# A change to a kernel

A Trainium2 kernel in raw Bass. Each change is traced through the code before it is run; then its result is given, and at the end why.

## The inputs

From the reference program:

~~~python
D_MODEL = 1024
BATCH = 1
SEQ = 256
DEPTH = 2
CTX_LEN = 256
GRID_W = 64
EPS = 1e-6
N_MOD = 6
HEAD_DIM = 64
ATTN_WIDTH = D_MODEL // 2
N_HEADS = ATTN_WIDTH // HEAD_DIM
N_KV_HEADS = 2
Q_PER_KV = N_HEADS // N_KV_HEADS
ROPE_THETA = 10000.0
ATTN_BLOCK = 128
SSD_WIDTH = D_MODEL - ATTN_WIDTH
SSD_HEAD_DIM = 64
SSD_HEADS = SSD_WIDTH // SSD_HEAD_DIM
SSD_GROUPS = 2
HEADS_PER_GROUP = SSD_HEADS // SSD_GROUPS
D_STATE = 128
CONV_WIDTH = 5
SSD_CHUNK = 128
D_FF = -(-8 * D_MODEL // (3 * 256)) * 256
Q_DIM = N_HEADS * HEAD_DIM
KV_DIM = N_KV_HEADS * HEAD_DIM
BC_DIM = SSD_GROUPS * D_STATE
XBC_DIM = SSD_WIDTH + 2 * BC_DIM
IN_DIM = Q_DIM + 2 * KV_DIM + SSD_WIDTH + XBC_DIM + SSD_HEADS
IN_SPLITS = (Q_DIM, Q_DIM + KV_DIM, Q_DIM + 2 * KV_DIM, Q_DIM + 2 * KV_DIM + SSD_WIDTH,
             Q_DIM + 2 * KV_DIM + SSD_WIDTH + XBC_DIM)
N_HEADS_2 = D_MODEL // HEAD_DIM
N_KV_HEADS_2 = 4
GROUP = N_HEADS_2 // N_KV_HEADS_2
RMS_EPS = 1e-6
NEG_INF = -1e30
def setup_inputs(seed=0):
    out = dict(first_inputs(seed))
    for name, value in second_inputs(seed + 1).items():
        if name != "x":
            out[name + "_2"] = value
    return out
def setup_inputs(seed=0):
    import zlib
    import numpy as np
    out = dict(_drawn_inputs(seed))
    spreads = {}
    factors = {'q_norm': 8.0,
     'k_norm': 8.0,
     'conv_b': 3.399,
     'd_skip': 2.742,
     'attn_gain_2': 3.714,
     'b_ada_2': 3.697,
     'kv_gain_2': 8.0,
     'b_kv_ada_2': 8.0,
     'cmp_pe_k_2': 5.642}
    for name, (base, spread) in spreads.items():
        noise = np.random.default_rng([zlib.crc32(name.encode()), seed]).standard_normal(out[name].shape)
        drawn = base * np.exp(spread * noise) if base else spread * noise
        out[name] = jnp.asarray(drawn.astype(out[name].dtype))
    for name, factor in factors.items():
        out[name] = (out[name] * factor).astype(out[name].dtype)
    return out
~~~

## The kernel

This version passes the check below. Parts that the changes do not touch are left out, as marked.

~~~python
import math
import numpy as np
import concourse.bass as bass
from concourse import mybir
# ... lines 5 to 10 stand in the diff
P = 128
D = 1024
KD = D // P
T = 256
NT = T // P
EPS = 1e-6
NEG = -1e30
TAKEN = -3e38
HD = 64
LAT, CTX = 0, 1
# ... lines 21 to 25 left out
FCOL = 256
NEXP = 8
# ... lines 28 to 31 left out
class Engine:
    def __init__(self, nc, engine, name):
        self.e, self.sem, self.n, self.met = engine, nc.alloc_semaphore(name), 0, {}
    def now(self):
        return (self.sem, self.n)
    def wait(self, *marks):
        for sem, value in marks:
            if value > self.met.get(sem.name, 0):
                self.e.wait_ge(sem, value)
                self.met[sem.name] = value
    def op(self, f, *a, after=(), **k):
        self.wait(*after, self.now())
        return self.free(f, *a, **k)
    def free(self, f, *a, **k):
        f(*a, **k).then_inc(self.sem, 1)
        self.n += 1
        return self.now()
class Slot:
    def __init__(self, nc, name, ap):
        self.ap, self.sem, self.n, self.reader = ap, nc.alloc_semaphore(name), 0, None
def bc(ap, axis, n):
    shape = list(ap.shape)
    return ap.unsqueeze(axis).broadcast_to(shape[:axis] + [n] + shape[axis:])
def constants():
    p = np.arange(P)
    tri = (p[:, None] <= p[None, :]).astype(np.float32)
    c = {"ident": np.eye(P, dtype=np.float32), "ones": np.ones((P, P), np.float32)}
    c["tri"] = np.stack([tri, tri.T], 1)
    c["trineg"] = np.where(c["tri"] > 0, 0.0, NEG).astype(np.float32)
    pos = np.arange(T)
    fr = (np.float32(ROPE_THETA) ** (-np.arange(16, dtype=np.float32) / np.float32(16))).astype(np.float32)
    ang = np.concatenate([(pos // 64).astype(np.float32)[:, None] * fr, (pos % 64).astype(np.float32)[:, None] * fr], 1)
    cos, sin = np.cos(ang.astype(np.float64)), np.sin(ang.astype(np.float64))
    tab = np.stack([np.concatenate([cos, cos], 1), np.concatenate([-sin, sin], 1)], 1)
    c["axial"] = tab.reshape(NT, P, 2, HD).transpose(1, 0, 2, 3).astype(np.float32)
    inv = np.float32(1.0) / (np.float32(ROPE_THETA) ** (np.arange(0, HD, 2, dtype=np.float32) / np.float32(HD)))
    c["inv"] = np.broadcast_to(inv.astype(np.float32), (P, 32)).copy()
    key = np.arange(T)
    tok = (np.arange(NT)[None, :] * P + p[:, None])
    c["causal"] = np.where(key[None, None, :] <= tok[:, :, None], 0.0, NEG).astype(np.float32)
    end = np.arange(NCMP) * CMPS + CMPL - 1
    ok = end[None, None, :] <= tok[:, :, None]
    c["cmpmask"] = np.stack([np.where(ok, 0.0, NEG), ok], 2).astype(np.float32)
    c["iota"] = np.broadcast_to(np.arange(P, dtype=np.float32), (P, P)).copy()
    sel = np.zeros((2, 2, P), np.float32)
    sel[0, 0], sel[1, 1] = 1.0, 1.0
    c["sel"] = sel
    return c
def build(nc, i, out):
    sp = Engine(nc, nc.sync, "s_sp")
    pe = Engine(nc, nc.tensor, "s_pe")
    ve = Engine(nc, nc.vector, "s_ve")
    ac = Engine(nc, nc.scalar, "s_ac")
    po = Engine(nc, nc.gpsimd, "s_po")
# ... lines 86 to 104 stand in the diff
    const = {}
    s_par = nc.alloc_semaphore("s_par")
    par = [0]
    def param(dst, src):
        nc.scalar.dma_start(dst, src).then_inc(s_par, 16)
        par[0] += 16
    for name, arr in constants().items():
        flat = arr.reshape(arr.shape[0], -1)
        buf = sb("c_" + name, list(flat.shape))
        param(buf[:], nc.inline_tensor(flat, name="k_" + name).ap())
        const[name] = buf
# ... lines 116 to 122 left out
    ccol = sb("ccol", [P, 3, KD])
    cs = sb("cs", [P, KD, 4])
    gcol = sb("gcol", [P, 9, KD])
    for n, name in enumerate(["c", "c_ctx", "c_2"]):
        src = i[name] if name == "c_ctx" else i[name][0]
        param(ccol[:, n, :], src.rearrange("(p k) -> p k", k=KD))
    gains = [("norm_mix_pre", 0), ("norm_mix_pre", 1), ("norm_ffn_pre", 0), ("norm_ffn_pre", 1),
             ("attn_gain_2", 0), ("attn_gain_2", 1), ("ffn_gain_2", 0), ("ffn_gain_2", 1), ("kv_gain_2", None)]
    for n, (name, l) in enumerate(gains):
        src = i[name] if l is None else i[name][l]
        param(gcol[:, n, :], src.rearrange("(p k) -> p k", k=KD))
    qkn = sb("qkn", [P, 2, 2, HD])
    dtp = sb("dtp", [P, 2, 3, 2, 8])
    ssdn = sb("ssdn", [P, 512])
    for l in range(2):
# ... lines 138 to 143 left out
        taps = (xn, tmp)[l]
        param(taps[0:5, :], i["conv_w"][l])
        param(taps[5:6, :], i["conv_b"][l:l + 1])
    posi = sb("posi", [P, NT], I32)
    with nc.allow_non_contiguous_dma(reason="256 positions"):
        param(posi[:], i["positions_2"][0].rearrange("(t p) -> p t", p=P))
    wr = sb("wr", [P, KD, NEXP])
    param(wr[:], i["moe_w_router_2"][0].rearrange("(p k) e -> p k e", k=KD))
    w2 = sb("w2", [P, 2, 2, HD])
    pe16 = sb("pe16", [16, 2, P])
# ... lines 154 to 156 left out
    for s, name in ((LAT, "x"), (CTX, "ctx")):
        param(x[:, s], i[name][0].rearrange("(t p) d -> p t d", p=P))
    convp = sb("convp", [P, 2, KD, 6])
    col = sb("col", [P, 2, 3, 2, KD])
    st = sb("st", [P, 64])
    rope2 = sb("rope2", [P, NT, 2, HD])
# ... lines 163 to 169 left out
    def bank_for_pe(b):
        pe.wait(*bank_free[b])
        return psum[:, b, :]
    def read_by(b, *marks):
        bank_free[b] = list(marks)
    def load_rows(*pairs):
        ac.wait(ve.now(), ac.now())
        for dst, src in pairs:
            nc.scalar.dma_start(dst, src).then_inc(s_row, 16)
# ... lines 179 to 185 left out
    for l in range(2):
        bk = bank_for_pe(l)
        for k in range(KD):
            pe.free(t.transpose, bk[:, 6 * k:6 * k + 6], (xn, tmp)[l][0:6, k * P:(k + 1) * P], ident[0:6, 0:6])
        ve.op(v.tensor_copy, convp[:, l], bk[:, 0:48].rearrange("p (k j) -> p k j", j=6), after=[pe.now()])
        read_by(l, ve.now())
    pe2 = sb("pe2", [P, 2, 16])
# ... lines 193 to 197 left out
    tw = work[:, 0:512].rearrange("p (n t f) -> p n t f", n=8, t=NT)
    ang, kk, r, rc, m = (tw[:, n] for n in range(5))
    c1, c2 = 6.28125, float(np.float32(0.0019350052))
# ... lines 201 to 225 left out
    def fetch(slot, *pairs):
        if slot.reader:
            sp.wait(slot.reader)
        for dst, src in pairs:
            nc.sync.dma_start(dst, src).then_inc(slot.sem, 16)
            slot.n += 16
        return (slot.sem, slot.n)
# ... lines 233 to 243 left out
    def fetch_half(n):
# ... lines 245 to 250 left out
        nc.sync.dma_start(slot.ap[:].rearrange("p (k n) -> p k n", k=4),
                          wv[:, 4 * (n % 2):4 * (n % 2) + 4, j * 512:(j + 1) * 512]).then_inc(slot.sem, 16)
# ... lines 253 to 273 left out
    def modulations():
        load_bias(0)
        for q, ((name, w, b, nt, first, m), j) in enumerate(mod_tiles):
            u = q % NSTAGE
            rows_ = stage[0:m, u * 512:(u + 1) * 512]
            for half in range(2):
                n = 2 * q + half
                look_ahead(n + 1 if allow_ahead[0] else n)
                if half == 0:
# ... lines 283 to 286 left out
                for k in range(4):
                    if k == 0:
                        pe.wait((slot.sem, slot.n))
                        if half == 0:
                            pe.wait(*bank_free[7])
                    mm = t.matmul(psum[0:m, 7, :], cs[:, 4 * half + k, first:first + m], slot.ap[:, k * 512:(k + 1) * 512],
                                  start=(half == 0 and k == 0), stop=(half == 1 and k == 3))
                    if k == 3:
                        mm.then_inc(pe.sem, 1)
                        pe.n += 1
                        slot.reader = pe.now()
                        if half == 1:
                            summed = ve.op(v.tensor_tensor, rows_, rows_, psum[0:m, 7, :], ALU.add,
# ... lines 300 to 306 left out
    def fill(n):
        for _ in range(n):
# ... lines 309 to 320 left out
    def load_columns(job, m, *parts):
# ... lines 322 to 324 left out
        for which, blk, gain in parts:
            for s in range(m):
                for c, row in ((1, blk), (0, blk + 1)):
                    nc.gpsimd.dma_start(col[:, s, which, c, :], row_of[job][s, row * D:(row + 1) * D].rearrange(
                        "(p k) -> p k", k=KD)).then_inc(s_col, 16)
                    cols_n[0] += 16
        for which, blk, gain in parts:
            for s in range(m):
                c0 = col[:, s, which, 0, :]
                ve.op(v.scalar_tensor_tensor, c0, c0, 1.0, gcol[:, gain, :], ALU.add, ALU.mult, after=[(s_col, cols_n[0])])
# ... lines 335 to 338 left out
    def next_gate(u):
        if grow_of and len([1 for x_ in asked if x_[1] == u]) == 0:
# ... lines 341 to 344 left out
            nc.gpsimd.dma_start(grow[:, u, :], row_of[job][s, blk * D:(blk + 1) * D].partition_broadcast(P)).then_inc(s_grow[u], 16)
# ... lines 346 to 348 left out
    def take_gate():
        _, u = asked[0]
        return grow[:, u, :], (s_grow[u], grow_n[u])
    def gate_read():
        _, u = asked.pop(0)
        grow_free[u] = ve.now()
        next_gate(u)
    def rstd(dst, n, width):
        m_ = st[:, 48:48 + width]
        ve.op(v.tensor_scalar, m_, dst, 1.0 / n, EPS, ALU.mult, ALU.add, after=[ac.now()])
        ac.op(a.activation, dst, m_, ACT.Sqrt, after=[ve.now()])
        ve.op(v.reciprocal, dst, dst, after=[ac.now()])
        ve.op(v.tensor_tensor, m_, m_, dst, ALU.mult)
        ve.op(v.tensor_tensor, m_, m_, dst, ALU.mult)
        ve.op(v.tensor_scalar, m_, m_, -0.5, 1.5, ALU.mult, ALU.add)
        ve.op(v.tensor_tensor, dst, dst, m_, ALU.mult)
# ... lines 365 to 373 stand in the diff
                pe.wait(ac.now())
                for k in range(4):
                    pe.free(t.transpose, bk[:, k * P:(k + 1) * P], xn[:, 4 * half + k:D:KD], ident[:])
                for k in range(4):
                    kk_ = 4 * half + k
                    ve.op(v.tensor_scalar, XT[:, kk_, tt * P:(tt + 1) * P], bk[:, k * P:(k + 1) * P],
                          col[:, s, which, 0, kk_:kk_ + 1], col[:, s, which, 1, kk_:kk_ + 1],
                          ALU.mult, ALU.add, after=[pe.now()])
                read_by(half, ve.now())
    def cat_T():
        for tt in range(NT):
            for half in range(2):
                b = 4 + half
                bk = bank_for_pe(b)
                pe.wait(ve.now(), ac.now())
                for k in range(4):
                    pe.free(t.transpose, bk[:, k * P:(k + 1) * P], cat[:, tt, 4 * half + k:D:KD], ident[:])
                ve.op(v.tensor_copy, XT[:, 4 * half:4 * half + 4, tt * P:(tt + 1) * P],
                      bk.rearrange("p (k q) -> p k q", k=4), after=[pe.now()])
                read_by(b, ve.now())
    def product(w, c0, c1, sink, banks):
        wv = w.rearrange("(p k) n -> p k n", k=KD)
        nb = 0
        for c in range(c0, c1, 512):
            n = min(512, c1 - c)
            slot = w_slot()
            tile = slot.ap[:, 0:KD * n].rearrange("p (k n) -> p k n", k=KD)
            pe.wait(fetch(slot, (tile, wv[:, :, c:c + n])))
            pe.wait(ve.now())
            for tt in range(NT):
# ... lines 404 to 406 left out
                for k in range(KD):
                    mm = t.matmul(bk[:, 0:n], XT[:, k, tt * P:(tt + 1) * P], tile[:, k, :],
                                  start=(k == 0), stop=(k == KD - 1))
                mm.then_inc(pe.sem, 1)
# ... lines 411 to 413 left out
    def keep_in(buf):
        def sink(tt, c, n, b):
            if tt == 0:
                ac.op(a.activation, buf[:, tt, c:c + n], psum[:, b, 0:n], ACT.Copy, after=[pe.now()])
                read_by(b, ac.now())
            else:
                ve.op(v.tensor_copy, buf[:, tt, c:c + n], psum[:, b, 0:n], after=[pe.now()])
                read_by(b, ve.now())
        return sink
    def add_normed(s, n):
        g, there = take_gate()
        ve.op(v.tensor_tensor, g, g, prow[:, n, :], ALU.mult, after=[(s_row, rows[0]), there])
# ... lines 426 to 452 stand in the diff
    hb = work[:, 512:1024].rearrange("p (t n) -> p t n", t=NT)
    hT = work[:, 1024:2048].rearrange("p (a k q) -> p a k q", a=2, k=2)
    moe_y = cat[:]
    def hold(engine, sem, value):
        if not isinstance(value, int) or value > 0:
            engine.wait_ge(sem, value)
    def open_slots():
        settle()
        ws, ds = [w_slots[(ring["w"] + u) % 2] for u in range(2)], [d_slots[(ring["d"] + u) % 2] for u in range(2)]
        for s in ws + ds:
            if s.reader:
                sp.wait(s.reader)
        return ws, ds
    def close_slots(ws, ds, total):
        ring["w"] += total
        ring["d"] += total
        for u in range(2):
            steps_u = (total + 1 - u) // 2
            ws[u].n += 32 * steps_u
# ... lines 472 to 482 stand in the diff
            return (i_ - u) * (per // 2) + (n0[u] + per)
# ... lines 484 to 499 stand in the diff
            a.activation(sg[:, tt, :], psum[:, 4 + tt, 0:FCOL], ACT.Silu).then_inc(fs["silu"], 1)
        def hidden(i_, tt):
            hold(v, fs["silu"], value("silu", 2, i_, tt + 1))
            hold(v, fs["tr"], value("tr", 2, i_, tt - 1))
            v.tensor_tensor(hb[:, tt, :], sg[:, tt, :], psum[:, 4 + tt, FCOL:512], ALU.mult).then_inc(fs["h"], 1)
        def turn(i_, u, tt):
            hold(t, fs["h"], value("h", 2, i_, tt + 1))
            hold(t, fs["ev"], value("ev", 2, i_, tt - 1))
            for k in range(2):
                mm = t.transpose(psum[:, 6 + tt, k * P:(k + 1) * P], hb[:, tt, k:FCOL:2], ident[:])
# ... lines 510 to 554 stand in the diff
        gv = [w.rearrange("(p k) n -> p k n", k=KD) for w in (wg, wu)]
        dv = wd.rearrange("(i p k) n -> p i k n", p=P, k=2)
        ffn(FDENSE // FCOL, lambda c, i_: gv[c][:, :, bass.ds(i_ * FCOL, FCOL)],
            lambda i_: dv[:, bass.ds(i_, 1)].rearrange("p i k n -> p (i k) n"))
    def heads_T(src, tt, heads, dst, offset):
        for h0 in range(0, heads, 4):
            n = min(4, heads - h0)
            b = 4 + (h0 // 4) % 2
            bk = bank_for_pe(b)
            pe.wait(ve.now(), ac.now())
            for h in range(n):
                pe.free(t.transpose, bk[0:HD, h * P:(h + 1) * P], src[:, (h0 + h) * HD:(h0 + h + 1) * HD], ident[:])
            ac.op(a.activation, dst[0:HD, h0:h0 + n, offset + tt * P:offset + (tt + 1) * P],
                  bk[0:HD, 0:n * P].rearrange("p (h q) -> p h q", h=n), ACT.Copy, after=[pe.now()])
            read_by(b, ac.now())
    def rope(src, heads, cos, sin):
        d = src.rearrange("p (h f) -> p h f", f=HD)
        o = tmp[:, 0:heads * HD].rearrange("p (h f) -> p h f", f=HD)
# ... lines 573 to 575 left out
        ve.op(v.tensor_tensor, d, d, o, ALU.add)
    Pm = work[:, 0:1536].rearrange("p (a n) -> p a n", a=3)
    PT = work[:, 1536:2560].rearrange("p (a n) -> p a n", a=2)
    msum = st[:, 16:40]
    def attention(heads, per_kv, qT, kT, keys, vals, bias, finish):
# ... lines 581 to 585 left out
        def scores(u):
            tt, h = units[u]
            nk, buf = keys(tt), u % 3
            sbank = (0, 1, 6)[buf]
# ... lines 590 to 592 left out
            mx = msum[:, buf:buf + 1]
            sm = msum[:, 3 + 8 * ((u // 8) % 2) + u % 8:][:, 0:1]
            p_ = Pm[:, buf, 0:nk]
            free = [turned[u - 3]] if u >= 3 else []
            if bias is None:
                ve.op(v.tensor_reduce, mx, bk[:, 0:nk], AX, ALU.max, after=[qk] + ([exp_of[u - 3]] if u >= 3 else []))
                m_ = ve.op(v.tensor_scalar, mx, mx, -0.125, None, ALU.mult)
                exp_of[u] = ac.op(a.activation, p_, bk[:, 0:nk], ACT.Exp, bias=mx, scale=0.125, accum_out=sm,
                                  after=[m_] + free + ([outs[u // 8 - 2]] if u // 8 >= 2 else []))
                read_by(sbank, exp_of[u])
            else:
                m_ = ve.op(v.scalar_tensor_tensor, p_, bk[:, 0:nk], 0.125, bias(tt)[:, 0:nk], ALU.mult, ALU.add,
# ... lines 605 to 607 left out
                exp_of[u] = ac.op(a.activation, p_, p_, ACT.Exp, bias=mx, scale=1.0, accum_out=sm,
# ... lines 609 to 618 left out
        def values(u):
# ... lines 620 to 624 left out
            for b in range(nk // P):
                mm = t.matmul(o[:, (h % 8) * HD:(h % 8 + 1) * HD], PT[:, par_, b * P:(b + 1) * P],
                              vals(h // per_kv, b), start=(b == 0), stop=(b == nk // P - 1))
            mm.then_inc(pe.sem, 1)
# ... lines 629 to 643 left out
    def into_cat(tt, h0, o, inv):
        ve.op(v.tensor_tensor, cat[:, tt, h0 * HD:(h0 + 8) * HD].rearrange("p (h f) -> p h f", f=HD),
              o, bc(inv, 2, HD), ALU.mult)
    proj = wide[:, 0:NT * IN1].rearrange("p (t n) -> p t n", t=NT)
    off = [0]
    def cut(n):
        off[0] += n
        return arena[:, off[0] - n:off[0]]
# ... lines 652 to 666 left out
    def ssd(l, s, with_y):
# ... lines 668 to 685 left out
        for tt in range(NT):
# ... lines 687 to 702 left out
        ac.op(a.activation, e_, e_, ACT.Exp, after=[ve.now()])
        ve.op(v.tensor_scalar, u_, e_, 1.0, None, ALU.add, after=[ac.now()])
        ac.op(a.activation, ln, u_, ACT.Ln, after=[ve.now()])
        ve.op(v.tensor_scalar, u_, u_, 1.0, None, ALU.subtract, after=[ac.now()])
# ... lines 707 to 725 left out
        for d in range(2):
            for n, tt in enumerate((0, 1) if d == 0 else (1, 0)):
                fresh = s == CTX and n == 0
                last = s == LAT and n == 1
# ... lines 730 to 742 left out
                xh = xtok[:, tt, :].rearrange("p (h f) -> p h f", f=HD)
# ... lines 744 to 796 left out
        if with_y:
            for tt in range(NT):
# ... lines 799 to 804 left out
                ss = st[:, tt:tt + 1]
# ... lines 806 to 808 left out
    def mixer_in(l, s):
        normed_T(s, 0)
        product(i["w_in"][l], 0, IN1, keep_in(proj), [0, 1, 2, 3])
        for tt in range(NT):
# ... lines 813 to 816 left out
            ss = st[:, 0:10]
# ... lines 818 to 871 left out
    for tt in range(NT):
# ... lines 873 to 881 left out
    for tt in range(NT):
# ... lines 883 to 899 left out
        for _ in range(TOPK // 8):
# ... lines 901 to 934 left out
    for tt in range(NT):
# ... lines 936 to 940 left out
    for n in range(2):
        for tt in range(NT):
# ... lines 943 to 950 left out
            lo = 1 if tt == 0 else 0
            ve.op(v.tensor_copy, win[HD:P, :, tt * P + lo - 1:(tt + 1) * P - 1], b3[HD:P, :, lo:P])
            read_by(2, ve.now())
        for c in range(16):
            ve.op(v.tensor_scalar, xw[:, c], win[:, :, 2 * c:2 * c + CMPS * (NCMP - 1) + 1:CMPS], pe2[:, n, c:c + 1], None,
                  ALU.add)
# ... lines 957 to 986 left out
    normed_T(LAT, 0)
    product(i["b_w_q_2"][0], 0, IN3, keep_in(projq), [0, 1, 2, 3])
    for tt in range(NT):
        rope(projq[:, tt, 0:1024], 16, rope2[:, tt, 0, :], rope2[:, tt, 1, :])
        heads_T(projq[:, tt, 0:1024], tt, 16, qT2, 0)
    ac.op(a.activation, gcf, projq[:, :, 1024:IN3], ACT.Exp, scale=-1.0, after=[ve.now()])
    ve.op(v.tensor_scalar, gcf, gcf, 1.0, None, ALU.add, after=[ac.now()])
    ve.op(v.reciprocal, gcf, gcf)
    for tt in range(NT):
# ... lines 996 to 1001 left out
        ve.op(v.tensor_scalar, pc, s3, 0.125, None, ALU.mult, after=[pe.now()])
        read_by(0, ve.now())
        ve.op(v.tensor_tensor, pc, pc, bc(cmpmask[:, tt, 0, :], 1, 16), ALU.add)
        ve.op(v.tensor_reduce, cmx[:, 0:16], pc, AX, ALU.max)
        ve.op(v.tensor_tensor, pc, pc, bc(cmx[:, 0:16], 2, NCMP), ALU.subtract)
        ac.op(a.activation, pc, pc, ACT.Exp, after=[ve.now()])
        ve.op(v.tensor_reduce, cmx[:, 16:32], pc, AX, ALU.add, after=[ac.now()])
# ... lines 1009 to 1028 left out
    def add_branch(branch):
        def finish(tt, h0, o, inv):
            ve.op(v.tensor_tensor, inv, inv, gcf[:, tt, 3 * h0 + branch:3 * h0 + branch + 22:3], ALU.mult)
            th = tmp[:, 0:512].rearrange("p (h f) -> p h f", f=HD)
            ve.op(v.tensor_tensor, th, o, bc(inv, 2, HD), ALU.mult)
            dst = cat[:, tt, h0 * HD:(h0 + 8) * HD]
            ve.op(v.tensor_tensor, dst, dst, tmp[:, 0:512], ALU.add)
# ... lines 1036 to 1039 left out
    project_out(i["b_w_out_2"][0])
    add_gated(acc_tile)
    normed_T(LAT, 1)
    load_rows((prow[:, 0, :], i["final_gain_2"].partition_broadcast(P)))
    off[0] = 0
    utok = cut(2 * D).rearrange("p (t n) -> p t n", t=NT)
    XTe = cut(D).rearrange("p (k q) -> p k q", k=KD)
    onehot = cut(256).rearrange("p (t q) -> p t q", t=NT)
# ... lines 1048 to 1053 stand in the diff
    top, topf, one, cnt = (cut(8) for _ in range(4))
    topi, full = sb("topi", [P, 8], U32), sb("full", [P, 1], I32)
    ve.op(v.memset, gate, 0.0)
    ve.op(v.memset, slot_of, -1.0)
    ve.op(v.memset, moe_y, 0.0)
    iota8, iotas = const["iota"][:, 0:8], const["iota"][:]
    for tt in range(NT):
        bk = bank_for_pe(4)
        pe.wait(ve.now())
        for k in range(KD):
            pe.free(t.matmul, bk[:, 0:NEXP], XT[:, k, tt * P:(tt + 1) * P], wr[:, k, :], start=(k == 0), stop=(k == KD - 1))
        ve.op(v.tensor_copy, one, bk[:, 0:NEXP], after=[pe.now()])
# ... lines 1066 to 1069 left out
        ve.op(v.tensor_tensor, top[:, 2:3], top[:, 1:2], top[:, 0:1], ALU.subtract)
        ac.op(a.activation, top[:, 3:4], top[:, 2:3], ACT.Exp, after=[ve.now()])
        ve.op(v.tensor_scalar, top[:, 4:5], top[:, 3:4], 1.0, None, ALU.add, after=[ac.now()])
# ... lines 1073 to 1077 left out
        ve.op(v.tensor_tensor, g8, g8, one, ALU.add)
        ve.op(v.tensor_scalar, m8_, iota8, topf[:, 0:1], None, ALU.is_equal)
        ve.op(v.tensor_scalar, one, iota8, topf[:, 1:2], None, ALU.is_equal)
        ve.op(v.tensor_tensor, m8_, m8_, one, ALU.add)
# ... lines 1082 to 1092 left out
    ve.op(v.tensor_scalar, slot_of[:, 0, :, 0:8], slot_of[:, 0, :, 0:8], 1.0, None, ALU.subtract)
    ve.op(v.tensor_scalar, slot_of[:, 1, :, 0:8], slot_of[:, 0, :, 0:8], float(P), None, ALU.subtract)
    ve.op(v.tensor_scalar, full[:], cnt[:, 0:1], float(P), None, ALU.is_gt)
    for tt in range(NT):
        for half in range(2):
            bk = bank_for_pe(5)
            for k in range(4):
                pe.free(t.transpose, bk[:, k * P:(k + 1) * P], XT[:, 4 * half + k, tt * P:(tt + 1) * P], ident[:])
            ve.op(v.tensor_copy, utok[:, tt, half * 512:(half + 1) * 512], bk, after=[pe.now()])
            read_by(5, ve.now())
# ... lines 1103 to 1109 stand in the diff
    s_start = nc.alloc_semaphore("s_start")
    nc.gpsimd.drain().then_inc(s_start, 1)
    for e_ in (pe, ve, ac):
        e_.wait((s_start, 1))
    meet()
# ... lines 1115 to 1123 stand in the diff
            def of(name, per, plus):
                return e * per + (base[name] + plus)
            def landed(n0, per, u, i_):
                return (e * steps + i_) * (per // 2) + (n0[u] + per - u * (per // 2))
# ... lines 1128 to 1146 stand in the diff
                a.wait_ge(fs["gu"], at("gu", i_, 1))
                a.wait_ge(fs["h"], at("h", i_, -1))
                a.activation(sg1[:, u, :], psum[:, 2 + u, 0:FCOL], ACT.Silu).then_inc(fs["silu"], 1)
            def hidden(i_, u):
                v.wait_ge(fs["silu"], at("silu", i_, 1))
                v.wait_ge(fs["tr"], at("tr", i_, -1))
                v.tensor_tensor(hb1[:, u, :], sg1[:, u, :], psum[:, 2 + u, FCOL:512], ALU.mult).then_inc(fs["h"], 1)
            def turn(i_, u):
                t.wait_ge(fs["h"], at("h", i_, 1))
                t.wait_ge(fs["ev"], at("ev", i_, -1))
                for k in range(2):
                    mm = t.transpose(psum[:, 4 + u, k * P:(k + 1) * P], hb1[:, u, k:FCOL:2], ident[:])
# ... lines 1159 to 1193 stand in the diff
                                      ALU.is_equal, ALU.mult)
            ins.then_inc(fs["gated"], 1)
            t.wait_ge(fs["gated"], of("gated", 1, 1))
            t.wait_ge(fs["xte"], of("xte", 2, 4))
            for tt in range(NT):
                mm = t.transpose(psum[:, 6, tt * P:(tt + 1) * P], gated[:, tt, :], ident[:])
            mm.then_inc(fs["scat_t"], 1)
            v.wait_ge(fs["scat_t"], of("scat_t", 1, 1))
            v.wait_ge(fs["back"], of("back", 4, 0))
            v.tensor_copy(scat, psum[:, 6, 0:256].rearrange("p (t q) -> p t q", t=NT)).then_inc(fs["scat"], 1)
            downs(steps - 1, 1, stop=True)
            a.wait_ge(fs["dn"], at("dn", steps, 0))
            a.wait_ge(fs["back"], of("back", 4, 0))
            for h in range(2):
                a.activation(yexp[:, h * 512:(h + 1) * 512], psum[:, h, :], ACT.Copy).then_inc(fs["yexp"], 1)
            t.wait_ge(fs["scat"], of("scat", 1, 1))
            for q in range(4):
                h, tt = q // 2, q % 2
                t.wait_ge(fs["yexp"], of("yexp", 2, h + 1))
                if q >= 2:
                    t.wait_ge(fs["ysum"], of("ysum", 4, q - 1))
                t.matmul(psum[:, 6 + tt, :], scat[:, tt, :], yexp[:, h * 512:(h + 1) * 512],
                         start=True, stop=True).then_inc(fs["back"], 1)
                v.wait_ge(fs["back"], of("back", 4, q + 1))
                v.wait_ge(fs["ysum"], of("ysum", 4, 0))
                y = moe_y[:, tt, h * 512:(h + 1) * 512]
                v.tensor_tensor(y, y, psum[:, 6 + tt, :], ALU.add).then_inc(fs["ysum"], 1)
        def gather(e, of):
            v.wait_ge(fs["xsum"], of("xsum", 2, 2))
            for tt in range(NT):
                ins = v.tensor_scalar(onehot[:, tt, :], iotas, slot_of[:, c, tt, bass.ds(e, 1)], None, ALU.is_equal)
            ins.then_inc(fs["onehot"], 1)
            t.wait_ge(fs["onehot"], of("onehot", 1, 2))
            t.wait_ge(fs["ysum"], of("ysum", 4, 0))
            for half in range(2):
                for k in range(4):
                    kk_ = 4 * half + k
                    for tt in range(NT):
                        mm = t.matmul(psum[:, 6 + half, k * P:(k + 1) * P], utok[:, tt, kk_ * P:(kk_ + 1) * P],
                                      onehot[:, tt, :], start=(tt == 0), stop=(tt == NT - 1))
                mm.then_inc(fs["xsum"], 1)
                a.wait_ge(fs["xsum"], of("xsum", 2, 3 + half))
                a.activation(XTe[:, 4 * half:4 * half + 4, :], psum[:, 6 + half, :].rearrange("p (k q) -> p k q", k=4),
                             ACT.Copy).then_inc(fs["xte"], 1)
        gather(0, lambda name, per, plus: base[name] + plus - (per if name != "ysum" else 0))
# ... lines 1239 to 1246 stand in the diff
        close_slots(ws, ds, total)
        for e_ in (nc.tensor, nc.vector, nc.scalar):
            e_.wait_ge(fs["ysum"], fn["ysum"])
            e_.wait_ge(fs["xte"], fn["xte"])
    moe(0)
    for e_ in (nc.tensor, nc.vector, nc.scalar, nc.sync, nc.gpsimd):
        e_.wait_ge(ve.sem, ve.n)
    overfull = nc.values_load(full[0:1, 0:1], min_val=0, max_val=1)
    with nc.If(overfull > 0):
        moe(1)
    add_gated(lambda tt: moe_y[:, tt, :])
    s_out = nc.alloc_semaphore("s_out")
# ... lines 1259 to 1265 stand in the diff
        nc.sync.wait_ge(ve.sem, ve.n)
        nc.sync.dma_start(ov[:, tt, :], cat[:, tt, :]).then_inc(s_out, 16)
    nc.sync.wait_ge(s_out, 16 * NT)
NAMES = ["x", "c", "ctx", "c_ctx", "w_mod", "b_mod", "norm_mix_pre", "norm_mix_post", "norm_ffn_pre",
         "norm_ffn_post", "w_in", "q_norm", "k_norm", "conv_w", "conv_b", "dt_bias_fwd", "dt_bias_bwd",
         "a_log_fwd", "a_log_bwd", "d_skip", "ssd_norm", "w_out", "w_gate", "w_up", "w_down", "c_2",
         "positions_2", "attn_gain_2", "ffn_gain_2", "w_ada_2", "b_ada_2", "a_w_in_2", "a_w_out_2",
# ... lines 1273 to 1276 left out
def kernel(**inputs):
# ... lines 1278 to 1283 left out
    for name in NAMES:
        a = _np.ascontiguousarray(inputs[name])
        arrays["in_" + name] = a
        args[name] = nc.dram_tensor("in_" + name, a.shape, _mybir.dt.from_np(a.dtype), kind="ExternalInput").ap()
    out = nc.dram_tensor("out", (1, T, D), F32, kind="ExternalOutput").ap()
# ... lines 1289 to 1291 left out
~~~

## The check

Each version is built for the chip and then run in the instruction-level simulator with its race detector on. The run must end, and the outputs must be finite and agree with the reference within bounds. A version can fail by a data race, a semaphore race, a deadlock, NaN or inf, wrong values, a read of memory that it has not written, or a refusal by the build. The simulator fills memory that was never written with NaN and refuses most reads of bytes that still belong to an earlier tile. The race detector takes semaphore waits and drains, with what follows from them, as order. Queue order serves between TensorE's matmuls and transposes, except in the row-tile case below; on another engine it does not order a compute instruction's write after an earlier compute instruction's read, whatever the distance. It also counts as data races, when nothing orders them, two engines on one PSUM bank and 32-partition quadrant, reads included; two matmuls from different row tiles of one tiling mode into one bank and quadrant; and two Pool instructions in which different Q7 cores both read or both write the same 16 partitions, the cores being counted from each operand's start partition. A wait on an engine's compute instruction covers its earlier compute instructions. Most reads of SBUF or PSUM bytes last written under another tensor's name are refused, padding included.

## Change 1, to the kernel above

~~~diff
--- before.py
+++ after.py
@@ -5,6 +5,8 @@
 F32 = mybir.dt.float32
 I32 = mybir.dt.int32
 U32 = mybir.dt.uint32
+F32R = mybir.dt.float32r
+HIGH = 0xFFFFF000
 ALU = mybir.AluOpType
 ACT = mybir.ActivationFunctionType
 AX = mybir.AxisListType.X
@@ -86,19 +88,27 @@
     v, a, t = nc.vector, nc.scalar, nc.tensor
     def sb(name, shape, dt=F32):
         return nc.alloc_sbuf_tensor(name, shape, dt)
+    views = {}
+    def sb_r(name, shape):
+        buf = sb(name, shape)
+        start = nc.sbuf_base - 4 * int(np.prod(shape[1:]))
+        views[buf.name] = nc.alloc_sbuf_tensor_at(name + "_r", shape, F32R, offset=start)
+        return buf
+    def one_pass(ap):
+        return bass.AP(tensor=views[ap.tensor.name], offset=ap.offset, ap=ap.ap)
     x = sb("x", [P, 2, NT, D])
-    wide = sb("wide", [P, 5216])
-    XT = sb("XT", [P, KD, T])
-    cat = sb("cat", [P, NT, D])
+    wide = sb_r("wide", [P, 5216])
+    XT = sb_r("XT", [P, KD, T])
+    cat = sb_r("cat", [P, NT, D])
     stage = sb("stage", [2, 3 * 512])
     grow = sb("grow", [P, 2, D])
     prow = sb("prow", [P, 2, D])
-    xn = sb("xn", [P, D])
-    tmp = sb("tmp", [P, D])
-    arena = sb("arena", [P, 11904])
-    work = sb("work", [P, 3072])
-    w_slots = [Slot(nc, f"s_w{s}", sb(f"wslot{s}", [P, 4096])) for s in range(2)]
-    d_slots = [Slot(nc, f"s_d{s}", sb(f"dslot{s}", [P, 2048])) for s in range(2)]
+    scratch = sb_r("scratch", [P, 2 * D])
+    xn, tmp = scratch[:, 0:D], scratch[:, D:2 * D]
+    arena = sb_r("arena", [P, 11904])
+    work = sb_r("work", [P, 3072])
+    w_slots = [Slot(nc, f"s_w{s}", sb_r(f"wslot{s}", [P, 4096])) for s in range(2)]
+    d_slots = [Slot(nc, f"s_d{s}", sb_r(f"dslot{s}", [P, 2048])) for s in range(2)]
     ring = {"w": 0, "d": 0}
     psum = nc.alloc_psum_tensor("psum", [P, 8, 512], F32)
     bank_free = [[] for _ in range(8)]
@@ -365,9 +375,9 @@
     def normed_T(s, which):
         for tt in range(NT):
             ss = st[:, tt:tt + 1]
-            ac.op(a.activation, xn[:], x[:, s, tt, :], ACT.Square, accum_out=ss, after=[ve.now(), pe.now()])
+            ac.op(a.activation, xn, x[:, s, tt, :], ACT.Square, accum_out=ss, after=[ve.now(), pe.now()])
             rstd(ss, D, 1)
-            ac.op(a.activation, xn[:], x[:, s, tt, :], ACT.Copy, scale=ss, after=[ve.now()])
+            ac.op(a.activation, xn, x[:, s, tt, :], ACT.Copy, scale=ss, after=[ve.now()])
             fill(3)
             for half in range(2):
                 bk = bank_for_pe(half)
@@ -426,27 +436,28 @@
         for tt in range(NT):
             acc = acc_tile(tt)
             ss = st[:, tt:tt + 1]
-            ac.op(a.activation, xn[:], acc, ACT.Square, accum_out=ss, after=[ve.now(), pe.now()])
+            ac.op(a.activation, xn, acc, ACT.Square, accum_out=ss, after=[ve.now(), pe.now()])
             rstd(ss, D, 1)
-            ve.op(v.scalar_tensor_tensor, tmp[:], acc, ss, g, ALU.mult, ALU.mult, after=[pe.now()])
+            ve.op(v.scalar_tensor_tensor, tmp, acc, ss, g, ALU.mult, ALU.mult, after=[pe.now()])
             for b in (2 * tt, 2 * tt + 1):
                 read_by(b, ve.now(), ac.now())
-            ve.op(v.tensor_tensor, x[:, s, tt, :], x[:, s, tt, :], tmp[:], ALU.add)
+            ve.op(v.tensor_tensor, x[:, s, tt, :], x[:, s, tt, :], tmp, ALU.add)
         gate_read()
     def add_gated(source):
         g, there = take_gate()
         for tt in range(NT):
-            ve.op(v.tensor_tensor, tmp[:], source(tt), g, ALU.mult, after=[pe.now(), there])
+            ve.op(v.tensor_tensor, tmp, source(tt), g, ALU.mult, after=[pe.now(), there])
             for b in (2 * tt, 2 * tt + 1):
                 read_by(b, ve.now())
-            ve.op(v.tensor_tensor, x[:, LAT, tt, :], x[:, LAT, tt, :], tmp[:], ALU.add)
+            ve.op(v.tensor_tensor, x[:, LAT, tt, :], x[:, LAT, tt, :], tmp, ALU.add)
         gate_read()
     def project_out(w):
         cat_T()
         product(w, 0, D, lambda tt, c, n, b: None, [0, 2, 1, 3])
     def acc_tile(tt):
         return psum[:, 2 * tt:2 * tt + 2, :].rearrange("p b n -> p (b n)")
-    names = ["gu", "silu", "h", "tr", "ev", "dn"]
+    names = ["gu", "silu", "h", "tr", "eh", "ev", "dn", "wh", "wl", "dh", "dl"]
+    w_late = [Slot(nc, f"s_v{u}", w_slots[u].ap) for u in range(2)]
     fs = {n: nc.alloc_semaphore("s_f" + n) for n in names}
     fn = dict.fromkeys(names, 0)
     sg = work[:, 0:512].rearrange("p (t n) -> p t n", t=NT)
@@ -472,11 +483,24 @@
             ds[u].n += 16 * steps_u
             ws[u].reader = (fs["gu"], fn["gu"])
             ds[u].reader = (fs["dn"], fn["dn"])
+    def products3(out_, hi, lo, w_hi, w_lo, start, stop):
+        hi, lo, w_hi, w_lo = (one_pass(z) for z in (hi, lo, w_hi, w_lo))
+        t.matmul(out_, hi, w_hi, start=start, stop=False)
+        t.matmul(out_, hi, w_lo, start=False, stop=False)
+        return t.matmul(out_, lo, w_hi, start=False, stop=stop)
+    def high(hi, src):
+        return v.tensor_scalar(hi.bitcast(U32), src.bitcast(U32), HIGH, None, ALU.bitwise_and)
     def ffn(steps, gate_up, down):
         meet()
         base = dict(fn)
         ws, ds = open_slots()
-        wn, dn_ = [s.n for s in ws], [s.n for s in ds]
+        wn, dn_, wn2 = [s.n for s in ws], [s.n for s in ds], [s.n for s in w_late]
+        wl_ = [w_late[w_slots.index(s)] for s in ws]
+        wn2 = [s.n for s in wl_]
+        w_hi = [arena[:, 0:4096], arena[:, 4096:8192]]
+        d_hi = [arena[:, 8192:10240], cat[:].rearrange("p t n -> p (t n)")]
+        x_hi = scratch[:].rearrange("p (k q) -> p k q", k=KD)
+        hl = work[:, 2048:3072].rearrange("p (a k q) -> p a k q", a=2, k=2)
         def value(name, per, i_, plus):
             return i_ * per + (base[name] + plus)
         def landed(n0, per, u, i_):
@@ -484,16 +508,33 @@
         def load(i_, u):
             hold(nc.sync, fs["gu"], value("gu", 2, i_, -2))
             tile = ws[u].ap[:].rearrange("p (k c n) -> p k c n", k=KD, c=2)
-            for c in range(2):
-                nc.sync.dma_start(tile[:, :, c, :], gate_up(c, i_)).then_inc(ws[u].sem, 16)
+            for half, sem in ((0, ws[u].sem), (1, wl_[u].sem)):
+                for c in range(2):
+                    nc.sync.dma_start(tile[:, 4 * half:4 * half + 4, c, :],
+                                      gate_up(c, i_)[:, 4 * half:4 * half + 4]).then_inc(sem, 16)
             hold(nc.sync, fs["dn"], value("dn", 1, i_, -1))
             nc.sync.dma_start(ds[u].ap[:].rearrange("p (k n) -> p k n", k=2), down(i_)).then_inc(ds[u].sem, 16)
+        def split_w(i_, u, half):
+            hold(v, (ws[u], wl_[u])[half].sem, landed((wn, wn2)[half], 32, u, i_))
+            hold(v, fs["gu"], value("gu", 2, i_, -2))
+            lo, hi = ws[u].ap[:, half * 2048:(half + 1) * 2048], w_hi[u][:, half * 2048:(half + 1) * 2048]
+            high(hi, lo).then_inc(fs["wh"], 1)
+            hold(v, fs["wh"], value("wh", 2, i_, half + 1))
+            v.tensor_tensor(lo, lo, hi, ALU.subtract).then_inc(fs["wl"], 1)
+        def split_d(i_, u):
+            hold(v, ds[u].sem, landed(dn_, 16, u, i_))
+            hold(v, fs["dn"], value("dn", 1, i_, -1))
+            high(d_hi[u], ds[u].ap[:]).then_inc(fs["dh"], 1)
+            hold(v, fs["dh"], value("dh", 1, i_, 1))
+            v.tensor_tensor(ds[u].ap[:], ds[u].ap[:], d_hi[u], ALU.subtract).then_inc(fs["dl"], 1)
         def up(i_, u, tt):
-            hold(t, ws[u].sem, landed(wn, 32, u, i_))
             hold(t, fs["h"], value("h", 2, i_, tt - 1))
             for k in range(KD):
-                mm = t.matmul(psum[:, 4 + tt, :], XT[:, k, tt * P:(tt + 1) * P],
-                              ws[u].ap[:, k * 512:(k + 1) * 512], start=(k == 0), stop=(k == KD - 1))
+                if k % 4 == 0:
+                    hold(t, fs["wl"], value("wl", 2, i_, k // 4 + 1))
+                cols = slice(k * 512, (k + 1) * 512)
+                mm = products3(psum[:, 4 + tt, :], x_hi[:, k, tt * P:(tt + 1) * P], XT[:, k, tt * P:(tt + 1) * P],
+                               w_hi[u][:, cols], ws[u].ap[:, cols], k == 0, k == KD - 1)
             mm.then_inc(fs["gu"], 1)
             hold(a, fs["gu"], value("gu", 2, i_, tt + 1))
             hold(a, fs["h"], value("h", 2, i_, tt - 1))
@@ -510,45 +551,61 @@
             mm.then_inc(fs["tr"], 1)
             hold(v, fs["tr"], value("tr", 2, i_, tt + 1))
             hold(v, fs["dn"], value("dn", 1, i_, -1))
-            v.tensor_copy(hT[:, u, :, tt * P:(tt + 1) * P],
-                          psum[:, 6 + tt, 0:256].rearrange("p (k q) -> p k q", k=2)).then_inc(fs["ev"], 1)
+            src = psum[:, 6 + tt, 0:256].rearrange("p (k q) -> p k q", k=2)
+            hi, lo = (z[:, u, :, tt * P:(tt + 1) * P] for z in (hT, hl))
+            high(hi, src).then_inc(fs["eh"], 1)
+            hold(v, fs["eh"], value("eh", 2, i_, tt + 1))
+            v.tensor_tensor(lo, src, hi, ALU.subtract).then_inc(fs["ev"], 1)
         def downs(i_, u, start, stop):
-            hold(t, ds[u].sem, landed(dn_, 16, u, i_))
+            hold(t, fs["dl"], value("dl", 1, i_, 1))
             hold(t, fs["ev"], value("ev", 2, i_, 2))
             for tt in range(NT):
                 for k in range(2):
                     for h in range(2):
-                        mm = t.matmul(psum[:, 2 * tt + h, :], hT[:, u, k, tt * P:(tt + 1) * P],
-                                      ds[u].ap[:, k * D + h * 512:k * D + (h + 1) * 512],
-                                      start=start and k == 0, stop=stop and k == 1)
+                        cols, q = slice(k * D + h * 512, k * D + (h + 1) * 512), slice(tt * P, (tt + 1) * P)
+                        mm = products3(psum[:, 2 * tt + h, :], hT[:, u, k, q], hl[:, u, k, q], d_hi[u][:, cols],
+                                       ds[u].ap[:, cols], start and k == 0, stop and k == 1)
             mm.then_inc(fs["dn"], 1)
-        def step(i_, u):
-            load(i_, u)
+        def step(i_, u, ahead_=True):
             up(i_, u, 0)
             if not isinstance(i_, int) or i_ > 0:
                 turn(i_ - 1, 1 - u, 1)
+            if ahead_:
+                load(i_ + 1, 1 - u)
+                split_w(i_ + 1, 1 - u, 0)
             hidden(i_, 0)
+            split_d(i_, u)
             up(i_, u, 1)
+            if ahead_:
+                split_w(i_ + 1, 1 - u, 1)
             hidden(i_, 1)
             turn(i_, u, 0)
+        ve.op(high, x_hi, XT[:])
+        ve.op(v.tensor_tensor, XT[:], XT[:], x_hi, ALU.subtract)
+        pe.wait(ve.now())
+        load(0, 0)
+        split_w(0, 0, 0)
+        split_w(0, 0, 1)
         step(0, 0)
         step(1, 1)
         downs(0, 0, True, False)
-        pairs = (steps - 2) // 2
+        pairs = (steps - 3) // 2
         with nc.Fori(0, pairs) as r:
             for u in range(2):
                 step(r * 2 + (2 + u), u)
                 downs(r * 2 + (1 + u), 1 - u, False, False)
-        last = 2 + 2 * pairs
-        if last < steps:
-            step(last, 0)
-            downs(last - 1, 1, False, False)
+        for last in range(2 + 2 * pairs, steps):
+            step(last, last % 2, last < steps - 1)
+            downs(last - 1, (last - 1) % 2, False, False)
         turn(steps - 1, (steps - 1) % 2, 1)
         downs(steps - 1, (steps - 1) % 2, False, True)
-        for n in ("gu", "silu", "h", "tr", "ev"):
+        for n in ("gu", "silu", "h", "tr", "eh", "ev", "wh", "wl"):
             fn[n] += 2 * steps
-        fn["dn"] += steps
+        for n in ("dn", "dh", "dl"):
+            fn[n] += steps
         close_slots(ws, ds, steps)
+        for u in range(2):
+            wl_[u].n += 32 * ((steps + 1 - u) // 2)
         for e_ in (pe, ve, ac):
             e_.wait((fs["dn"], fn["dn"]), (fs["ev"], fn["ev"]))
     def dense(wg, wu, wd):
@@ -1048,6 +1105,9 @@
     gated = cut(256).rearrange("p (t q) -> p t q", t=NT)
     scat = cut(256).rearrange("p (t q) -> p t q", t=NT)
     yexp = cut(D)
+    w_hi = [cut(2048) for _ in range(2)]
+    d_hi = [wide[:, 2048 * u:2048 * (u + 1)] for u in range(2)]
+    xe_hi, xe_lo = (cut(512).rearrange("p (k q) -> p k q", k=4) for _ in range(2))
     gate = cut(2 * 9).rearrange("p (t e) -> p t e", t=NT)
     slot_of = cut(4 * 9).rearrange("p (c t e) -> p c t e", c=2, t=NT)
     member = cut(16).rearrange("p (t e) -> p t e", t=NT)
@@ -1103,7 +1163,7 @@
     gv = [i[n][0].rearrange("e (p k) n -> p e k n", k=KD) for n in ("moe_w_gate_2", "moe_w_up_2")]
     dv = i["moe_w_down_2"][0].rearrange("e (i p k) n -> p (e i) k n", p=P, k=2)
     steps = FEXP // FCOL
-    for n in ("onehot", "xsum", "xte", "gated", "scat_t", "scat", "yexp", "back", "ysum"):
+    for n in ("xh", "xl", "onehot", "xsum", "xte", "gated", "scat_t", "scat", "yexp", "back", "ysum"):
         fs[n] = nc.alloc_semaphore("s_m" + n)
         nc.gpsimd.sem_inc(fs[n], 1)
         fn[n] = 1
@@ -1115,9 +1175,11 @@
     def moe(c):
         base = dict(fn)
         ws, ds = open_slots()
-        wn, dn_ = [s.n for s in ws], [s.n for s in ds]
+        wl_ = [w_late[w_slots.index(s)] for s in ws]
+        wn, dn_, wn2 = [s.n for s in ws], [s.n for s in ds], [s.n for s in wl_]
         sg1, hb1 = sg, hb
         hT1 = hT[:, :, :, 0:P]
+        hl1 = work[:, 2048:2560].rearrange("p (a k q) -> p a k q", a=2, k=2)
         def run(e):
             def at(name, i_, plus):
                 return e * steps + i_ + (base[name] + plus)
@@ -1128,19 +1190,46 @@
             def load(i_, u):
                 nc.sync.wait_ge(fs["gu"], at("gu", i_, -1))
                 tile = ws[u].ap[:].rearrange("p (k c n) -> p k c n", k=KD, c=2)
-                for g in range(2):
-                    src = gv[g][:, bass.ds(e, 1), :, bass.ds(i_ * FCOL, FCOL)].rearrange("p e k n -> p (e k) n")
-                    nc.sync.dma_start(tile[:, :, g, :], src).then_inc(ws[u].sem, 16)
+                for half, sem in ((0, ws[u].sem), (1, wl_[u].sem)):
+                    ks = slice(4 * half, 4 * half + 4)
+                    for g in range(2):
+                        src = gv[g][:, bass.ds(e, 1), ks, bass.ds(i_ * FCOL, FCOL)].rearrange("p e k n -> p (e k) n")
+                        nc.sync.dma_start(tile[:, ks, g, :], src).then_inc(sem, 16)
+            def split_w(i_, u):
+                v.wait_ge(wl_[u].sem, landed(wn2, 32, u, i_))
+                v.wait_ge(fs["gu"], at("gu", i_, -1))
+                lo = ws[u].ap[:, 2048:4096]
+                high(w_hi[u], lo).then_inc(fs["wh"], 1)
+                v.wait_ge(fs["wh"], e * (steps - 1) + i_ + base["wh"])
+                v.tensor_tensor(lo, lo, w_hi[u], ALU.subtract).then_inc(fs["wl"], 1)
+            def split_d(i_, u):
+                v.wait_ge(ds[u].sem, landed(dn_, 16, u, i_))
+                v.wait_ge(fs["dn"], at("dn", i_, -1))
+                high(d_hi[u], ds[u].ap[:]).then_inc(fs["dh"], 1)
+                v.wait_ge(fs["dh"], at("dh", i_, 1))
+                v.tensor_tensor(ds[u].ap[:], ds[u].ap[:], d_hi[u], ALU.subtract).then_inc(fs["dl"], 1)
             def load_down(i_, u):
                 nc.sync.wait_ge(fs["dn"], at("dn", i_, -1))
                 nc.sync.dma_start(ds[u].ap[:].rearrange("p (k n) -> p k n", k=2),
                                   dv[:, bass.ds(e * steps + i_, 1)].rearrange("p i k n -> p (i k) n")).then_inc(ds[u].sem, 16)
             def up(i_, u):
+                whole = isinstance(i_, int) and i_ == 0
+                t.wait_ge(fs["h"], at("h", i_, -1))
+                if whole:
+                    t.wait_ge(fs["xte"], of("xte", 2, 2))
                 t.wait_ge(ws[u].sem, landed(wn, 32, u, i_))
-                t.wait_ge(fs["h"], at("h", i_, -1))
-                if isinstance(i_, int) and i_ == 0:
-                    t.wait_ge(fs["xte"], of("xte", 2, 2))
                 for k in range(KD):
+                    if k == 4 and whole:
+                        t.wait_ge(wl_[u].sem, landed(wn2, 32, u, i_))
+                    if k == 4 and not whole:
+                        t.wait_ge(fs["wl"], e * (steps - 1) + i_ + base["wl"])
+                        if isinstance(i_, int) and i_ == 1:
+                            t.wait_ge(fs["xl"], of("xl", 1, 1))
+                    if k >= 4 and not whole:
+                        cols, half = slice(k * 512, (k + 1) * 512), slice((k - 4) * 512, (k - 3) * 512)
+                        mm = products3(psum[:, 2 + u, :], xe_hi[:, k - 4, :], xe_lo[:, k - 4, :], w_hi[u][:, half],
+                                       ws[u].ap[:, cols], False, k == KD - 1)
+                        continue
                     mm = t.matmul(psum[:, 2 + u, :], XTe[:, k, :], ws[u].ap[:, k * 512:(k + 1) * 512],
                                   start=(k == 0), stop=(k == KD - 1))
                 mm.then_inc(fs["gu"], 1)
@@ -1159,35 +1248,54 @@
                 mm.then_inc(fs["tr"], 1)
                 v.wait_ge(fs["tr"], at("tr", i_, 1))
                 v.wait_ge(fs["dn"], at("dn", i_, -1))
-                v.tensor_copy(hT1[:, u], psum[:, 4 + u, 0:256].rearrange("p (k q) -> p k q", k=2)).then_inc(fs["ev"], 1)
+                src = psum[:, 4 + u, 0:256].rearrange("p (k q) -> p k q", k=2)
+                high(hT1[:, u], src).then_inc(fs["eh"], 1)
+                v.wait_ge(fs["eh"], at("eh", i_, 1))
+                v.tensor_tensor(hl1[:, u], src, hT1[:, u], ALU.subtract).then_inc(fs["ev"], 1)
             def downs(i_, u, start=False, stop=False):
-                t.wait_ge(ds[u].sem, landed(dn_, 16, u, i_))
+                t.wait_ge(fs["dl"], at("dl", i_, 1))
                 t.wait_ge(fs["ev"], at("ev", i_, 1))
                 if start:
                     t.wait_ge(fs["yexp"], of("yexp", 2, 0))
                 for k in range(2):
                     for h in range(2):
-                        mm = t.matmul(psum[:, h, :], hT1[:, u, k, :], ds[u].ap[:, k * D + h * 512:k * D + (h + 1) * 512],
-                                      start=start and k == 0, stop=stop and k == 1)
+                        cols = slice(k * D + h * 512, k * D + (h + 1) * 512)
+                        mm = products3(psum[:, h, :], hT1[:, u, k, :], hl1[:, u, k, :], d_hi[u][:, cols], ds[u].ap[:, cols],
+                                       start and k == 0, stop and k == 1)
                 mm.then_inc(fs["dn"], 1)
-            def step(i_, u):
-                load(i_, u)
+            def step(i_, u, ahead_=True):
+                if not isinstance(i_, int) or i_ > 1:
+                    split_d(i_ - 2, u)
                 up(i_, u)
+                if ahead_:
+                    load(i_ + 1, 1 - u)
                 if not isinstance(i_, int) or i_ > 0:
                     load_down(i_ - 1, 1 - u)
                     turn(i_ - 1, 1 - u)
+                elif isinstance(i_, int):
+                    v.wait_ge(fs["xte"], of("xte", 2, 2))
+                    high(xe_hi, XTe[:, 4:8]).then_inc(fs["xh"], 1)
+                    v.wait_ge(fs["xh"], of("xh", 1, 1))
+                    v.tensor_tensor(xe_lo, XTe[:, 4:8], xe_hi, ALU.subtract).then_inc(fs["xl"], 1)
                 hidden(i_, u)
+                if ahead_:
+                    split_w(i_ + 1, 1 - u)
                 if not isinstance(i_, int) or i_ > 1:
                     downs(i_ - 2, u, start=isinstance(i_, int) and i_ == 2)
+            load(0, 0)
             for i_ in range(4):
                 step(i_, i_ % 2)
-            with nc.Fori(0, (steps - 4) // 2) as r:
+            with nc.Fori(0, (steps - 6) // 2) as r:
                 for u in range(2):
                     step(r * 2 + (4 + u), u)
+            for i_ in (steps - 2, steps - 1):
+                step(i_, i_ % 2, i_ < steps - 1)
             load_down(steps - 1, 1)
+            split_d(steps - 2, 0)
             gather(e + 1, of)
             turn(steps - 1, 1)
             downs(steps - 2, 0)
+            split_d(steps - 1, 1)
             v.wait_ge(fs["scat_t"], of("scat_t", 1, 0))
             for tt in range(NT):
                 ins = v.tensor_scalar(gated[:, tt, :], iotas, slot_of[:, c, tt, bass.ds(e, 1)], gate[:, tt, bass.ds(e, 1)],
@@ -1239,8 +1347,12 @@
         with nc.Fori(0, NEXP) as e:
             run(e)
         total = NEXP * steps
-        for n in ("gu", "silu", "h", "tr", "ev", "dn"):
+        for n in ("gu", "silu", "h", "tr", "eh", "ev", "dn", "dh", "dl"):
             fn[n] += total
+        for n, count in (("wh", total - NEXP), ("wl", total - NEXP), ("xh", NEXP), ("xl", NEXP)):
+            fn[n] += count
+        for u in range(2):
+            wl_[u].n += 16 * total
         for n, per, more in (("onehot", 1, 1), ("xsum", 2, 2), ("xte", 2, 2), ("gated", 1, 0), ("scat_t", 1, 0),
                              ("scat", 1, 0), ("yexp", 2, 0), ("back", 4, 0), ("ysum", 4, 0)):
             fn[n] += per * NEXP + more
@@ -1259,7 +1371,7 @@
     ov = out[0].rearrange("(t p) d -> p t d", p=P)
     for tt in range(NT):
         ss = st[:, tt:tt + 1]
-        ac.op(a.activation, xn[:], x[:, LAT, tt, :], ACT.Square, accum_out=ss, after=[ve.now()])
+        ac.op(a.activation, xn, x[:, LAT, tt, :], ACT.Square, accum_out=ss, after=[ve.now()])
         rstd(ss, D, 1)
         ve.op(v.scalar_tensor_tensor, cat[:, tt, :], x[:, LAT, tt, :], ss, prow[:, 0, :], ALU.mult, ALU.mult,
               after=[(s_row, rows[0])])
~~~

### Trace

1. The diff, hunk by hunk.
- Constants: adds `F32R` and the mask `HIGH`.
- Allocation: `sb_r` allocates a float32 buffer, then a float32r tensor `name + "_r"` at `nc.sbuf_base - 4 * prod`. `one_pass` rebuilds an access pattern over that second tensor. `xn` and `tmp` become halves of `scratch`.
- `normed_T`, the adders and the final norm: spelling of `xn`/`tmp` only.
- FFN: new semaphores `eh, wh, wl, dh, dl` and the `w_late` semaphores. Weights load in halves. Vector splits feed `products3`. High parts go to `arena`, `cat`, `scratch` and `work`.
- MoE: new cuts `w_hi`, `xe_hi`, `xe_lo`, with `d_hi` in `wide`. Adds `xh`, `xl` and late halves, and changes step order and counts.

2. Do the view addresses match? For `wide`, 5216 * 4 = 20864 bytes per partition, and 20864 = 163 * 128. For `arena`, 11904 * 4 = 47616 = 372 * 128. The other sizes are powers of two or 3072 * 4 = 12288. Padding therefore does not shift the start if the base is the top of the last allocation. The views are meant to lie exactly on the buffers; they are not new storage with data of its own.

3. FFN loads, first trips with D_FF = 2816 and steps = 11. `load(0, 0)` puts two 16-increments on `ws[0].sem` and two on the late semaphore. `landed(..., 32, 0, 0)` is n0 + 32, so both halves match. Step 0 calls `load(1, 1)`; its target is n0[1] + 32. At i_ = 2 the target is n0 + 64. `pairs = (11 - 3) // 2 = 4`, so the loop covers 2 to 9, each trip loading the next. The tail is `step(10, 0, False)`, then `downs(9, 1)`, then `turn(10, 0, 1)`. All eleven tiles are loaded once.

4. Does a load overwrite a live slot? `load(i_ + 1, 1 - u)` holds `gu` at base + 2i. At i = 5 that is 10, so `up(4, 1)` is complete, the last reader of slot 1. The down part holds `dn` at base + 5, so `downs(4)` is complete. The high halves carry the same guards in `split_w` and `split_d`. An earlier vector read of `w_hi[u]` is covered too: `up` waited for `wl`, and the split waits for the resulting `gu`.

5. Can the splits deadlock? In step 5, `split_w(6, 0, 0)` precedes `hidden(5, 0)` on Vector. Its data needs Sync past the down load of tile 5, which needs `dn` at base + 4, hence `downs(3)`. TensorE issues `downs(3)` after step 4 and before step 5, and its `dl` and `ev` come from vector work of steps 3 and 4. `split_d(5, 1)` needs that same load. No cycle closes.

6. Evacuation: `high(hi, src).then_inc(fs["eh"], 1)`, then a wait for `eh`, then the subtraction with `ev`. PSUM bank 6 + tt stays with Vector until `ev`, and the next `turn` waits for 2i + tt - 1, exactly the previous evacuation of that bank. `hl` spans work 2048:3072, 2 * 2 * 256 = 1024 columns, beside `hT` at 1024:2048. One PSUM input per vector instruction is legal by the Trainium skill's PSUM page.

7. MoE counts. `wl` for tile 1 of expert 0 is base + 1; for expert 1 it is base + steps - 1 + 1. Tile 0 is not split, and fn adds `total - NEXP`, which agrees. Late loads cost 32 per tile and each slot has total / 2 tiles: 16 * total. `split_d(i_ - 2, u)` needs `load_down(i_ - 2)`, issued in step i_ - 1. Four steps, (steps - 6) // 2 pairs and two tail steps cover an even step count. These close.

8. `xe_hi` and `xe_lo`: may expert 1 overwrite them while expert 0 reads? Vector has already waited for `tr` of the last tile, which TensorE issued after the last `up`. `XTe` is refilled only after an `xsum` that follows an `up(1)` waiting for `xl`. The order holds.

9. Arena cuts: the old 4864 columns plus 4096 plus 1024 make 9984, and the small cuts stay below 11904. Whether any live arena data crosses an FFN is decided in omitted lines.

10. Mask and numbers: `0xFFFFF000` on a U32 view keeps 11 fraction bits. The Trainium skill's scalar-operand page says bit-vector mode passes raw 32-bit immediates. The dropped product is low times low, about 2^-22 relative, so accuracy gives no objection.

11. Who writes the bytes that `products3` reads, and under which name? In the first FFN, `ve.op(high, x_hi, XT[:])` writes `x_hi`, an access pattern over `scratch`; `bitcast` changes the type of that pattern. The subtraction writes `XT[:]` under `XT`. `split_w` writes `arena` and the `wslot` buffer. The matmul operands then pass through `tensor=views[ap.tensor.name]`, namely `scratch_r`, `XT_r`, `arena_r` and `wslot0_r` or `wslot1_r`.

12. Does any line write under an `_r` name first? `views` is used only in `sb_r` and `one_pass`, and every printed use of `one_pass` is a matmul input. DMA fills use `ws[u].ap`, vector writes use the plain names, and no handover line appears. The check refuses most reads of bytes last written under another tensor's name. The semaphore wait on `wl` supplies order but not a change of owner. The very first `t.matmul(out_, hi, w_hi, ...)` reads `scratch_r` and `arena_r`, neither of which was ever written under that name.

13. Weighing: the slot, bank and semaphore arithmetic closed, and no race or cycle was found. The name mismatch is met on every schedule at `up(0, 0, 0)` of the first FFN, before any result is formed. If the simulator judged ownership by address only, the rest would be expected to hold. By the stated rule the forecast is a refused read under the alias tensors.

Verdict before the run: it reads memory that it has not written, or goes out of bounds (chance of passing: 36 in 100).

### Result

The version read memory that it had not written, or went out of bounds.

~~~text
RuntimeError: Attempt to read data for sbuf tensor scratch_r_52 (id: 17) accessed memory that's potentially conflicting with
  - scratch (line 90, 
~~~

## Why change 1 failed

Another version passed the same check. Against the failing version:

~~~diff
--- before.py
+++ after.py
@@ -6,7 +6,6 @@
 I32 = mybir.dt.int32
 U32 = mybir.dt.uint32
 F32R = mybir.dt.float32r
-HIGH = 0xFFFFF000
 ALU = mybir.AluOpType
 ACT = mybir.ActivationFunctionType
 AX = mybir.AxisListType.X
@@ -489,7 +488,9 @@
         t.matmul(out_, hi, w_lo, start=False, stop=False)
         return t.matmul(out_, lo, w_hi, start=False, stop=stop)
     def high(hi, src):
-        return v.tensor_scalar(hi.bitcast(U32), src.bitcast(U32), HIGH, None, ALU.bitwise_and)
+        return v.tensor_copy(one_pass(hi), src)
+    def low(lo, src, hi):
+        return v.tensor_tensor(one_pass(lo), src, one_pass(hi), ALU.subtract)
     def ffn(steps, gate_up, down):
         meet()
         base = dict(fn)
@@ -520,13 +521,13 @@
             lo, hi = ws[u].ap[:, half * 2048:(half + 1) * 2048], w_hi[u][:, half * 2048:(half + 1) * 2048]
             high(hi, lo).then_inc(fs["wh"], 1)
             hold(v, fs["wh"], value("wh", 2, i_, half + 1))
-            v.tensor_tensor(lo, lo, hi, ALU.subtract).then_inc(fs["wl"], 1)
+            low(lo, lo, hi).then_inc(fs["wl"], 1)
         def split_d(i_, u):
             hold(v, ds[u].sem, landed(dn_, 16, u, i_))
             hold(v, fs["dn"], value("dn", 1, i_, -1))
             high(d_hi[u], ds[u].ap[:]).then_inc(fs["dh"], 1)
             hold(v, fs["dh"], value("dh", 1, i_, 1))
-            v.tensor_tensor(ds[u].ap[:], ds[u].ap[:], d_hi[u], ALU.subtract).then_inc(fs["dl"], 1)
+            low(ds[u].ap[:], ds[u].ap[:], d_hi[u]).then_inc(fs["dl"], 1)
         def up(i_, u, tt):
             hold(t, fs["h"], value("h", 2, i_, tt - 1))
             for k in range(KD):
@@ -555,7 +556,7 @@
             hi, lo = (z[:, u, :, tt * P:(tt + 1) * P] for z in (hT, hl))
             high(hi, src).then_inc(fs["eh"], 1)
             hold(v, fs["eh"], value("eh", 2, i_, tt + 1))
-            v.tensor_tensor(lo, src, hi, ALU.subtract).then_inc(fs["ev"], 1)
+            low(lo, src, hi).then_inc(fs["ev"], 1)
         def downs(i_, u, start, stop):
             hold(t, fs["dl"], value("dl", 1, i_, 1))
             hold(t, fs["ev"], value("ev", 2, i_, 2))
@@ -581,7 +582,7 @@
             hidden(i_, 1)
             turn(i_, u, 0)
         ve.op(high, x_hi, XT[:])
-        ve.op(v.tensor_tensor, XT[:], XT[:], x_hi, ALU.subtract)
+        ve.op(low, XT[:], XT[:], x_hi)
         pe.wait(ve.now())
         load(0, 0)
         split_w(0, 0, 0)
@@ -1201,13 +1202,13 @@
                 lo = ws[u].ap[:, 2048:4096]
                 high(w_hi[u], lo).then_inc(fs["wh"], 1)
                 v.wait_ge(fs["wh"], e * (steps - 1) + i_ + base["wh"])
-                v.tensor_tensor(lo, lo, w_hi[u], ALU.subtract).then_inc(fs["wl"], 1)
+                low(lo, lo, w_hi[u]).then_inc(fs["wl"], 1)
             def split_d(i_, u):
                 v.wait_ge(ds[u].sem, landed(dn_, 16, u, i_))
                 v.wait_ge(fs["dn"], at("dn", i_, -1))
                 high(d_hi[u], ds[u].ap[:]).then_inc(fs["dh"], 1)
                 v.wait_ge(fs["dh"], at("dh", i_, 1))
-                v.tensor_tensor(ds[u].ap[:], ds[u].ap[:], d_hi[u], ALU.subtract).then_inc(fs["dl"], 1)
+                low(ds[u].ap[:], ds[u].ap[:], d_hi[u]).then_inc(fs["dl"], 1)
             def load_down(i_, u):
                 nc.sync.wait_ge(fs["dn"], at("dn", i_, -1))
                 nc.sync.dma_start(ds[u].ap[:].rearrange("p (k n) -> p k n", k=2),
@@ -1251,7 +1252,7 @@
                 src = psum[:, 4 + u, 0:256].rearrange("p (k q) -> p k q", k=2)
                 high(hT1[:, u], src).then_inc(fs["eh"], 1)
                 v.wait_ge(fs["eh"], at("eh", i_, 1))
-                v.tensor_tensor(hl1[:, u], src, hT1[:, u], ALU.subtract).then_inc(fs["ev"], 1)
+                low(hl1[:, u], src, hT1[:, u]).then_inc(fs["ev"], 1)
             def downs(i_, u, start=False, stop=False):
                 t.wait_ge(fs["dl"], at("dl", i_, 1))
                 t.wait_ge(fs["ev"], at("ev", i_, 1))
@@ -1276,7 +1277,7 @@
                     v.wait_ge(fs["xte"], of("xte", 2, 2))
                     high(xe_hi, XTe[:, 4:8]).then_inc(fs["xh"], 1)
                     v.wait_ge(fs["xh"], of("xh", 1, 1))
-                    v.tensor_tensor(xe_lo, XTe[:, 4:8], xe_hi, ALU.subtract).then_inc(fs["xl"], 1)
+                    low(xe_lo, XTe[:, 4:8], xe_hi).then_inc(fs["xl"], 1)
                 hidden(i_, u)
                 if ahead_:
                     split_w(i_ + 1, 1 - u)
~~~

The rule comes from the check's text and the message: most reads of bytes last written under another tensor's name are refused. `sb_r` lays a float32r tensor over each buffer, and `one_pass` rebuilds an operand on `views[ap.tensor.name]`.

In the failing version only `products3` used it. `ve.op(high, x_hi, XT[:])` wrote through `hi.bitcast(U32)`, which the message shows still belongs to `scratch`. `pe.wait(ve.now())` ordered that write. The first read under the new name, `t.matmul(out_, hi, w_hi, ...)` in `up(0, 0, 0)`, then asked for `scratch_r`. The message names the pair `scratch_r_52` and `scratch`; that this matmul is the reader is likely.

The earlier kernel's matmuls read the plain names, and that protected them.

The repair writes `v.tensor_copy(one_pass(hi), src)` and `v.tensor_tensor(one_pass(lo), src, one_pass(hi), ALU.subtract)`, so each `products3` operand is written under its `_r` name. That satisfies the ownership rule. It also replaces the mask by a copy into float32r, which changes how the high part is formed.

Both names cover the same bytes and a semaphore orders the write, so the reported conflict is only the checker's. How a chip treats the unrounded low parts in a float32r matmul is not run.

The trace in hindsight. Step 12 decided it: every printed `one_pass` is a matmul input and no line writes under an `_r` name; the message names the `scratch` pair it predicted.

Step 4 is false in "`up(4, 1)` is complete, the last reader of slot 1". At i = 5, u is 1 and `load(i_ + 1, 1 - u)` fills slot 0, whose last reader is `up(4, 0)`. The count of 10 stands.

Step 9 left live arena data to omitted lines, and step 10 took the accuracy without a float32r rule. The failing run stopped too early to settle either; the passing version keeps the same buffers and step order and meets the bounds, with a different split. The result settles that ownership is not judged by address alone.

To carry over. When a change reads a buffer through a second tensor laid over the same bytes, check for each operand that its last writer before the first read uses that second name; a bitcast of the old access pattern and a semaphore wait do not supply it here.
